# A change to a kernel

A Trainium2 kernel in raw Bass. Each change is traced through the code before it is run; then its result is given, and at the end why.

## The inputs

From the reference program:

~~~python
D_MODEL = 1024
BATCH = 1
SEQ = 256
DEPTH = 1
SB_HEADS = 8
SB_HEAD_DIM = 64
MLA_HEADS = 8
QK_NOPE_DIM = 64
QK_ROPE_DIM = 32
V_HEAD_DIM = 64
Q_LORA_RANK = 256
KV_LORA_RANK = 128
SB_WIDTH = SB_HEADS * SB_HEAD_DIM
MLA_WIDTH = MLA_HEADS * V_HEAD_DIM
D_MIX = SB_WIDTH + MLA_WIDTH
IN_COLS = 3 * SB_WIDTH + Q_LORA_RANK + KV_LORA_RANK + QK_ROPE_DIM
D_FF = 2816
CONV_WIDTH = 3
PLE_DIM = 256
Q_BLOCK = 128
ROPE_THETA = 10000.0
NORM_EPS = 1e-6
MAX_POS_OFFSET = 4096
CHUNK = 64
D_MIX_2 = D_MODEL
C_CONV = D_MIX_2 // 4
CONV_WIDTH_2 = 31
N_HEADS = 8
HEAD_DIM = 64
D_ATT = N_HEADS * HEAD_DIM
D_Q_LAT = 256
D_KV_LAT = 128
IDX_HEADS = 8
IDX_DIM = 64
TOPK_MAX = 256
C_POOL = D_MIX_2 // 4
POOL_WINDOWS = (2, 4, 8, 16)
POOL_GROUP = C_POOL // 4
N_GROUPS = 4
EXPERTS_PER_GROUP = 8
N_EXPERTS = N_GROUPS * EXPERTS_PER_GROUP
D_EXPERT = 512
MOE_BLOCK = 128
EPS = 1e-6
IN_SPLITS = (C_CONV, C_CONV, D_Q_LAT, D_KV_LAT, IDX_HEADS * IDX_DIM, IDX_DIM, IDX_HEADS, C_POOL)
def setup_inputs(seed=0):
    out = dict(first_inputs(seed))
    for name, value in second_inputs(seed + 1).items():
        if name != "x":
            out[name + "_2"] = value
    return out
def setup_inputs(seed=0):
    import zlib
    import numpy as np
    out = dict(_drawn_inputs(seed))
    spreads = {}
    factors = {'conv_b': 6.183,
     'g_ple_gate': 5.526,
     'b_ple_gate': 8.0,
     'norm1_g_2': 8.0,
     'conv_b_2': 52.749,
     'conv_ln_g_2': 8.0,
     'conv_ln_b_2': 50.986,
     'q_norm_g_2': 8.0,
     'kv_norm_g_2': 8.0,
     'w_uq_2': 3.159,
     'w_uk_2': 3.061,
     'pool_scale_2': 5.623,
     'norm2_g_2': 5.33,
     'router_g_b_2': 8.0,
     'router_e_b_2': 8.0}
    for name, (base, spread) in spreads.items():
        noise = np.random.default_rng([zlib.crc32(name.encode()), seed]).standard_normal(out[name].shape)
        drawn = base * np.exp(spread * noise) if base else spread * noise
        out[name] = __import__('jax').numpy.asarray(drawn.astype(out[name].dtype))
    for name, factor in factors.items():
        out[name] = (out[name] * factor).astype(out[name].dtype)
    return out
~~~

## The kernel

This version passes the check below. Parts that the changes do not touch are left out, as marked.

~~~python
import math
import itertools
import concourse.bass as bass
from concourse import mybir
from contextlib import ExitStack
import numpy as np
F32 = mybir.dt.float32
F32R = mybir.dt.float32r
I32 = mybir.dt.int32
ALU = mybir.AluOpType
ACT = mybir.ActivationFunctionType
AX = mybir.AxisListType
S = 256
NE = 32
GROUPS = NE // 4
# ... lines 16 to 52 left out
class Signal:
    def __init__(self, sem, step=1):
        self.sem, self.step, self.value, self.final, self.at = sem, step, 0, 0, {}
    def __getitem__(self, key):
        return (self.sem, self.at[key]) if key in self.at or Program.counted else None
class Issue:
    def __init__(self, ins):
        self.ins = ins
    def then_inc(self, signal, *key):
        signal.value += signal.step
        signal.at[key[0] if len(key) == 1 else key] = signal.value
        if self.ins is not None:
            self.ins.then_inc(signal.sem, signal.step)
        return (signal.sem, signal.value)
class Program:
# ... lines 68 to 70 left out
    def wait_ge(self, *marks):
        for mark in marks:
            if mark is None:
                continue
            sem, value = mark
            if value > self.passed.get(id(sem), 0):
                self.passed[id(sem)] = value
                if self.e is not None:
                    self.e.wait_ge(sem, value)
# ... lines 80 to 85 left out
    def copy(self, o, i, scale=1.0):
        return Issue(self.e and self.e.activation(o, i, ACT.Copy, scale=scale))
# ... lines 88 to 97 left out
    def scalar_tensor_tensor(self, o, a, s, b, op0, op1):
        return Issue(self.e and self.e.scalar_tensor_tensor(out=o, in0=a, scalar=s, in1=b, op0=op0, op1=op1))
# ... lines 100 to 115 left out
    def dma_start(self, o, i):
        return Issue(self.e and self.e.dma_start(o, i))
def build(nc, A, out):
    with ExitStack() as ctx:
        def sb(name, shape, dt=F32):
            return ctx.enter_context(nc.sbuf_tensor(name, shape, dt))
        def sem(name):
# ... lines 123 to 132 left out
        sq = sb("sq", [128, 2048])
# ... lines 134 to 136 left out
        ar = sb("ar", [128, 17408])
# ... lines 138 to 143 left out
        ps = ctx.enter_context(nc.psum_tensor("ps", [128, 8, 512], F32))
        made = {}
        def signals(name):
            made[name] = tuple(Signal(sem(f"{e}_{name}")) for e in ("pe", "act", "dve", "pool"))
# ... lines 148 to 153 left out
        pe_wo, act_wo, dve_wo, pool_wo = signals("wo")
# ... lines 155 to 162 left out
        pe_exp, act_exp, dve_exp, pool_exp = signals("exp")
        pe_end, act_end, dve_end, pool_end = signals("end")
        ring_in = [Signal(sem(f"ring{i}_in"), 16) for i in range(RING)]
        landed = {n: Signal(sem(f"{n}_in"), 16) for n in (
            ["x0", "x2", "x4", "w0", "w1", "w2", "w4", "w6", "cols", "con", "rcount", "k4", "pos", "p", "brow", "crow"]
            + ["more3", "more6", "more7", "more8", "more9", "again17", "again18", "last0", "last1", "last2", "last3", "last4"])}
        stored = Signal(sem("stored"), 16)
        over_pe, over_act, over_dve = (Signal(sem(f"over_{e}")) for e in ("pe", "act", "dve"))
        over_in = [Signal(sem(f"over_ring{i}"), 16) for i in range(RING)]
        over_stored = Signal(sem("over_stored"), 16)
# ... lines 173 to 185 left out
        def bank(b, lo=0, hi=512):
            return ps[:, b, lo:hi]
# ... lines 188 to 278 left out
        YB = (4, 5, 6, 7)
# ... lines 280 to 314 left out
        G2ROW, FROW = 5888, 6912
# ... lines 316 to 322 left out
        part8, whole = misc[:, 16:32], misc[:, 32:38]
        END = GROUPS - 1
# ... lines 325 to 346 left out
        def last_place(i):
            return PLACE["exps", 12 * END + (8, 9, 10, 10, 11, 11, 11)[i]] * SLOT + (0, 0, 0, 2048, 0, 2048, 3072)[i]
# ... lines 349 to 354 left out
        def tensor(pe):
# ... lines 356 to 362 left out
            def idle_products(n, b):
                for _ in range(n):
                    pe.matmul(bank(b, 256, 384), ident, ident, True, True)
# ... lines 366 to 369 left out
            def mod_half(j, kk, *free):
                mod_slot(j, *free, parts=(kk,))
            def mod_slot(j, *free, parts=(0, 1)):
                b = 4 if j > 7 else 5
                pe.wait_ge(loaded("modw", j), pool_mod["cond", j // 10], *free)
                for kk in parts:
                    k = 2 * (j % 4) + kk
                    for q in range(4):
                        t = pe.matmul(ps[32 * q:32 * q + 32, b, :], ar[:, cond + 32 * k:cond + 32 * k + 32],
                                      slot("modw", j)[:, 2048 * kk + 512 * q:2048 * kk + 512 * q + 512],
                                      (j, kk) in ((4, 0), (8, 0), (10, 0)), (j, kk) in ((7, 1), (9, 1), (11, 1)))
                if kk:
# ... lines 382 to 400 left out
            column_sums(0, [(tile(sq, k), act_in["sq", k // 4]) for k in range(8)]).then_inc(pe_in, "sums")
# ... lines 402 to 447 left out
            stick_scores(0, act_in["root"], dve_in["rcol"])
# ... lines 449 to 491 left out
            for i in range(4):
                b = (4, 5, OB[1], OB[0])[i]
                pe.wait_ge(loaded("wqkv", 0), *((act_lat["root", 0], act_lat["root", 1]), (), (act_lat["v", 0],), (act_stick["o", 0],))[i])
# ... lines 495 to 552 left out
            pe.wait_ge(act_wo["sums", 0])
# ... lines 554 to 561 left out
            values("mla", 2, mla_p[0], vm, act_wo["root", 0])
            values("mla", 3, mla_p[1], vm)
            mod_total(0)
            def out_products(j, n, ks):
                o = bank(2 * j + n)
                for k in ks:
                    _, wh, wl = wo_part(n, k)
                    xh, xl = (fr[:, x + S * k + 128 * j:x + S * k + 128 * j + 128] for x in OX)
                    pe.wait_ge(act_wo["hi", n, k], act_wo["x_hi", k])
# ... lines 571 to 573 left out
                    pe.wait_ge(pool_wo["lo", n, k] if ("lo", n, k) in POOL_WO else dve_wo["lo", n, k])
                    pe.matmul(o, xh, wl, False, k == 7).then_inc(pe_wo, j, n, k)
            pe.wait_ge(act_soft["mla", "turned", 3])
            for n in range(2):
                for j in range(2):
                    out_products(j, n, range(4))
                    if (j, n) == (0, 0):
                        pe.wait_ge(dve_mod["mod", 0])
                        column_sums(5, [(tile(sq, k), act_wo["osq", k // 2]) for k in range(4)]).then_inc(pe_wo, "sums", 1)
                        pe.wait_ge(act_wo["sums", 1])
                        pe.matmul(half(5, 1), ones, sd[:, 1, :], True, True).then_inc(pe_wo, "total", 1)
            for n in range(2):
                for j in range(2):
                    out_products(j, n, range(4, 8))
            def to_features(name, TB, tokens=(0, 1), apart=False):
                for j in tokens:
                    pe.wait_ge(dve_joint[name, "dg", j], dve_joint[name, "mt", j, 1])
                    for k in range(8):
                        b, o = ((2 + k // 2, 128 * (k % 2)) if j else (k // 4, 128 * k % 512)) if apart else (k // 2, (k % 2) * S + 128 * j)
                        t = pe.matmul(bank(TB[b], o, o + 128), mt[:, 1024 * j + 128 * k:1024 * j + 128 * k + 128],
                                      dg[:, 128 * j:128 * j + 128], True, True)
                        if k % 2:
                            t.then_inc(pe_joint, name, "turn", j, k // 2)
            def token_sums(name, b, *free):
                pe.wait_ge(*free)
                column_sums(b, [(tile(sq, k), act_joint[name, "xsq", k // 2]) for k in range(8)]).then_inc(pe_joint, name, "sums")
            def token_columns(name, b):
                pe.wait_ge(act_joint[name, "sums"])
                for j in range(2):
                    t = pe.matmul(ps[:, b, S + j:S + j + 1], sd[:, 0, 128 * j:128 * j + 128], ones[:, 0:1], True, True)
# ... lines 604 to 611 stand in the diff
            for j in range(11):
                for k in range(8):
                    wh, wl = weight_place(8 * j + k)
                    pe.wait_ge((pool_up if ("lo", j, k) in POOL_UP else dve_up)["lo", j, k])
                    if j == 0:
                        pe.wait_ge(act_up["x_hi", k])
                    for m in range(4):
                        if k == 0 and m % 2 == 0:
                            pe.wait_ge(dve_up["conv", j - 2, m // 2] if j > 1 else
                                       (dve_mod["mod", 1] if m // 2 else dve_mod["sum", 1]) if j else dve_joint["mix", "x", 7])
                        o, c = half(up_bank(j, m // 2), m % 2), slice(128 * m, 128 * m + 128)
                        xh, xl = tile(fr, k, XH), tile(fr, k, XL)
                        pe.matmul(o, wh[:, c], xh, k == 0 and m % 2 == 0, False)
                        if j:
                            pe.matmul(o, wh[:, c], xl, False, False)
                        t = pe.matmul(o, wl[:, c], xh, False, j > 0 and k == 7)
                    if j == 0:
                        pe.wait_ge(dve_up["x_lo", k])
                        for m in range(4):
                            o, c = half(up_bank(j, m // 2), m % 2), slice(128 * m, 128 * m + 128)
                            t = pe.matmul(o, wh[:, c], tile(fr, k, XL), False, k == 7)
                    t.then_inc(pe_up, j, k)
            def down(f, j, n):
                wh, wl = weight_place(DOWN_ORDER.index((f, n)))
                fh, fl = (fr[:, o + S * f + 128 * j:o + S * f + 128 * j + 128] for o in (FH, FL))
                o = bank(DB[j, n])
                pe.wait_ge(dve_down["lo", f, n], pool_up["f_lo", f // 2])
                if f == 0:
                    pe.wait_ge(act_joint["mix", "rroot"], dve_up["h", 7], dve_joint["mix", "x", 3])
                pe.matmul(o, fh, wh, f == 0, False)
# ... lines 642 to 686 left out
            idle_products(10, 5)
# ... lines 688 to 690 left out
            idle_products(3, 5)
# ... lines 692 to 695 left out
            idle_products(7, 5)
# ... lines 697 to 760 left out
            pe.wait_ge(dve_conv["r", 0], act_conv["root", 0])
            turned_over(5, misc[:, 118:120]).then_inc(pe_conv, "over", 0)
            pe.wait_ge(dve_conv["r", 1], act_conv["root", 1])
# ... lines 764 to 790 left out
            pe.wait_ge(dve_conv["r", 2], act_conv["root", 2])
# ... lines 792 to 795 left out
            def mix_product(o, b, i, kk, n, last):
                t = pe.matmul(o, slot("wout2", i // 2)[:, kk * 512 + 256 * (i % 2) + 128 * n:kk * 512 + 256 * (i % 2) + 128 * n + 128],
                              tile(yT, kk), b not in started, last)
# ... lines 799 to 834 left out
            for kk in (0, 1, 6, 7, 2, 3):
                mix_product(bank(6, 0, S), 6, 2, kk, 0, False)
            def wout2_tile(k, ks):
                b, o = place[k]
                for kk in ks:
                    t = mix_product(bank(b, o, o + S), b, k // 2, kk, k % 2, kk == ks[-1])
# ... lines 841 to 863 left out
            def over_tokens(i):
                for c in range(4):
# ... lines 866 to 868 left out
                    pe.matmul(bank(YB[i], 128 * c, 128 * c + 128), xT[:, k * S + 128 * (i // 2):k * S + 128 * (i // 2) + 128], ident,
# ... lines 870 to 881 left out
            idle_products(3, 0)
            pe.wait_ge(dve_route["M"], act_route["root"])
# ... lines 884 to 902 left out
                            pe.wait_ge(act_route["h", 1])
                        if p == 2:
                            pe.wait_ge(dve_route["mxc"], dve_exp["x", 0, 4] if k % 2 else None)
                        t = pe.matmul(bank(b, c, c + 128), yT[:, 1024 * j + 128 * k:1024 * j + 128 * k + 128], choice(S_, 0)[:, j, :],
                                      j == 0, j == 1)
                    t.then_inc(pe_exp, "gather", 0, k)
            idle_products(2, 0)
            first_gather(0)
            pe.wait_ge(dve_route["key"])
            pe.matmul(ps[:, rk, 64:96], ones, M[:, 0, :], False, False)
            pe.matmul(ps[:, rk, 64:96], ones, M[:, 1, :], False, True).then_inc(pe_route, "count")
            def spread_row(i, c, free):
                for n in range(2):
                    pe.wait_ge(*free[n])
                    for k in range(4 * n, 4 * n + 4):
                        t = pe.matmul(bank(2 + n, 128 * (k % 4), 128 * (k % 4) + 128), c[:, k:k + 1].broadcast_to([128, 128]), ident,
                                      True, True)
                    t.then_inc(pe_exp, "row", i, n)
            def x_ready(g, k):
                if g:
                    return ((act_exp["x", g, 7],) if k // 4 else (dve_exp["x", g, 3],))
                return tuple((act_exp if i in (1, 3, 7) else dve_exp)["x", 0, i] for i in (k - k % 2, k - k % 2 + 1))
            for g in range(GROUPS):
                x0 = 1024 * (g % 2)
                for m in range(2):
                    for s in range(4):
                        j = 12 * g + 4 * m + s
                        for p in {1: (2,), 2: (3,)}.get(j, ()):
                            first_gather(p)
                        if j in (2, 3):
# ... lines 933 to 938 stand in the diff
                            if k == 0 and g == 0 and m == 0:
                                pe.wait_ge(dve_route["lg", 1])
                            for q in range(4):
                                t = pe.matmul(ps[32 * q:32 * q + 32, m, :], sq[:, x0 + 128 * k + 32 * q:x0 + 128 * k + 32 * q + 32],
                                              expert(j, 2048 * kk + 512 * q, 512), k == 0, k == 7)
                            t.then_inc(pe_exp, "slot", j, kk)
                            if j == 0 and kk == 0:
                                first_gather(1)
                if g == 0:
# ... lines 948 to 953 stand in the diff
                t.then_inc(pe_exp, "aT", g)
                pe.wait_ge(pool_exp["weighed", g, 1])
                for j in range(2):
                    t = pe.transpose(ps[:, 1, 128 * j:128 * j + 128], choice(SG, g)[:, j, :], ident)
                t.then_inc(pe_exp, "st", g)
                if g == END:
                    break
                pe.wait_ge(act_exp["aT", g], *((act_exp["row", 0, 1],) if g == 0 else (dve_exp["x", g + 1, 3],)))
                for k in range(4):
                    j = 12 * g + 8 + k
                    pe.wait_ge(expert_in(j))
                    for n in range(2):
                        for q in range(4):
                            t = pe.matmul(ps[32 * q:32 * q + 32, 2 + n, :], ar[:, aT + 128 * k + 32 * q:aT + 128 * k + 32 * q + 32],
                                          expert(j, 1024 * q + 512 * n, 512), k == 0, k == 3)
                    t.then_inc(pe_exp, "slot", j)
                for n in range(2):
                    pe.wait_ge(dve_exp["st", g], dve_exp["y", g, n])
                    for j in range(2):
                        pe.matmul(bank(YB[2 * j + n]), ar[:, st + 128 * j:st + 128 * j + 128], ar[:, ysb + 512 * n:ysb + 512 * n + 512],
                                  False, False).then_inc(pe_exp, "sum", g, j, n)
                if g == 0:
                    gather(1, 0)
# ... lines 977 to 982 stand in the diff
                pe.wait_ge(dve_end["y", i])
                for j in range(2):
                    o = ps[:, YB[2 * j + lo // 512], lo % 512:lo % 512 + n]
                    pe.wait_ge(act_end["sq", j, i - 1] if i in (1, 4, 5) else None)
                    pe.matmul(o, ar[:, st + 128 * j:st + 128 * j + 128], ar[:, ysb + lo:ysb + lo + n],
                              False, True).then_inc(pe_end, "sum", j, i)
            def end_products(i):
                n = END_PARTS[i][1]
                pe.wait_ge(loaded("exps", 12 * END + 8 + i) if i < 2 else landed[f"last{i - 2}"]["all"],
                           dve_end["y", i - 2] if i > 1 else None)
                b = 2 + i % 2
                for k in range(4):
                    for q in range(4):
                        o = last_place(i) + column_place(i, q, k)
                        t = pe.matmul(ps[32 * q:32 * q + 32, b, 0:n], ar[:, aT + 128 * k + 32 * q:aT + 128 * k + 32 * q + 32],
# ... lines 998 to 1003 stand in the diff
            end_products(2)
            end_products(3)
            end_sum(2)
            end_sum(3)
            for i in (4, 5, 6):
                end_products(i)
                if i > 4:
                    end_sum(i - 1)
            end_sum(6)
        def scalar(act):
            def row_root(o, i, dim):
                return act.activation(o, i, ACT.Sqrt, bias=eps, scale=1.0 / dim)
            def rounded(name, k, signal):
                src, hi, _ = part(name, k)
                act.wait_ge(landed["k4"]["all"] if name == "k" and k > 3 else loaded("win", part_src[name][0]))
                act.copy(hi, src).then_inc(signal, "hi", name, k)
            for i in range(2):
                act.wait_ge(*((landed["x0"]["all"], landed["x2"]["all"]) if i == 0 else (landed["x4"]["all"],)))
                act.activation(sq[:, 1024 * i:1024 * i + 1024], xT[:, 1024 * i:1024 * i + 1024], ACT.Square).then_inc(act_in, "sq", i)
                for k in range(4 * i, 4 * i + 4):
                    act.wait_ge(dve_in["h", k])
                    act.copy(tile(x_hi, k), tile(hT, k)).then_inc(act_in, "x_hi", k)
            act.wait_ge(landed["cols"]["all"])
            act.activation(silu_c, col("c", 0, 8), ACT.Silu).then_inc(act_mod, "silu")
            for k in range(6):
                if k == 5:
                    act.wait_ge(dve_in["pos"])
                rounded("k", k, act_in)
            act.wait_ge(pe_in["sums"])
            act.copy(sd[:, 0, :], half(0, 0)).then_inc(act_in, "sums")
            act.wait_ge(pe_in["total"], dve_in["eps"])
            row_root(sd[:, 0, :], half(0, 1), 32 * 1024).then_inc(act_in, "root")
# ... lines 1036 to 1078 left out
            for i, dim in enumerate((256, 128)):
                act.wait_ge(pe_lat["norm", i])
                row_root(sd[:, i, :], half(4 + i, 0), dim).then_inc(act_lat, "root", i)
# ... lines 1082 to 1114 left out
            def out_rounded(n, k):
# ... lines 1116 to 1120 left out
                act.copy(hi, src).then_inc(act_wo, "hi", n, k)
            def out_input(k):
                act.wait_ge(dve_wo["norm", k])
                act.copy(tile(fr, k, OX[0]), tile(hT, k)).then_inc(act_wo, "x_hi", k)
            def mla_out(p):
                o = oT[:, 1024 + 512 * p:1536 + 512 * p]
                act.wait_ge(pe_soft["mla", "values", 2 * p + 1])
                t = act.copy(o, bank(OB[p])).then_inc(act_wo, "o", p)
                act.wait_ge(t)
                act.activation(sq[:, 512 * p:512 * p + 512], o, ACT.Square).then_inc(act_wo, "osq", p)
            def group_sums(g):
                act.wait_ge(pe_wo["sums", g])
                act.copy(sd[:, g, :], half(5 if g else 7, 0)).then_inc(act_wo, "sums", g)
            def group_root(g):
                act.wait_ge(pe_wo["total", g])
                row_root(sd[:, g, :], half(5 if g else 7, 1), 32 * 512).then_inc(act_wo, "root", g)
# ... lines 1137 to 1174 left out
            def token_root(name, j):
                act.wait_ge(dve_joint[name, "total", j])
                row_root(fac[:, 2 + j:3 + j], fac[:, j:j + 1], 1024).then_inc(act_joint, name, "root", j)
# ... lines 1178 to 1333 left out
            for i, (b, dim, c) in enumerate(((5, 256, 116), (6, 128, 120))):
                act.wait_ge(pe_conv["norm", i])
                row_root(misc[:, c:c + 2], ps[:, b, 0:2], dim).then_inc(act_conv, "root", i)
# ... lines 1337 to 1346 left out
            row_root(misc[:, 124:126], ps[:, 3, 0:2], 256).then_inc(act_conv, "root", 2)
# ... lines 1348 to 1378 left out
            row_root(misc[:, 112:114], ps[:, ST, S:S + 2], 1024).then_inc(act_route, "root")
# ... lines 1380 to 1391 left out
                act.wait_ge(pe_exp["gather", g, 7], pe_exp["slot", 12 * (g - 2) + 7, 1] if g > 1 else None)
                for k in range(4, 8):
                    modulated(g, k, ps[:, 3, 128 * (k - 4):128 * (k - 4) + 128])
            def row(i, o):
                for n in range(2):
                    act.wait_ge(pe_exp["row", i, n])
                    act.copy(ar[:, o + 512 * n:o + 512 * n + 512], bank(2 + n)).then_inc(act_exp, "row", i, n)
            act.wait_ge(dve_conv["gc"])
            for k in (1, 3, 7):
                act.wait_ge(pe_exp["gather", 0, k])
                modulated(0, k, bank(3, 0, 128))
            for g in range(GROUPS):
                act.wait_ge(pe_exp["slot", 12 * g + 3, 1], dve_exp["av", g - 1] if g else None, pe_exp["slot", 12 * g - 1] if g else None)
                act.activation(ar[:, sl:sl + 512], W1, ACT.Silu).then_inc(act_exp, "silu", g)
                if g == 0:
                    row(0, G2ROW)
                act.wait_ge(pe_exp["aT", g])
                act.copy(ar[:, aT:aT + 512], bank(0)).then_inc(act_exp, "aT", g)
                if g < END:
                    gathered(g + 1)
                if g == 2:
                    row(1, FROW)
            act.tables("sqrt_and_others")
            for e, (i, lo, n) in enumerate(END_SQUARES):
                for j in range(2):
                    act.wait_ge(pe_end["sum", j, i])
                    act.activation(hT[:, 1024 * j + lo:1024 * j + lo + n], ps[:, YB[2 * j + lo // 512], lo % 512:lo % 512 + n], ACT.Square,
                                   accum_out=part8[:, 8 * j + e:8 * j + e + 1]).then_inc(act_end, "sq", j, i)
            for j in range(2):
                act.wait_ge(dve_end["total", j])
# ... lines 1422 to 1429 stand in the diff
                dve.wait_ge(ready)
                dve.tensor_tensor(lo, src, hi.bitcast(F32), ALU.subtract).then_inc(signal, "lo", name, k)
            dve.memset(misc[:, 0:1], EPS).then_inc(dve_in, "eps")
            dve.memset(yT[:, 0:256], 0.0).then_inc(dve_in, "zeros")
            for i in range(2):
                for k in range(4 * i, 4 * i + 4):
                    dve.wait_ge(landed[("x0", "x0", "x2", "x2", "x4", "x4", "x4", "x4")[k]]["all"])
                    dve.tensor_scalar(tile(hT, k), tile(xT, k), g_pre_mix[:, k:k + 1], None, ALU.mult).then_inc(dve_in, "h", k)
                for k in range(4 * i, 4 * i + 4):
                    dve.wait_ge(act_in["x_hi", k])
                    dve.tensor_tensor(tile(x_lo, k), tile(hT, k), tile(x_hi, k).bitcast(F32), ALU.subtract).then_inc(dve_in, "x_lo", k)
            pf, kk = ar[R2, rt:rt + S], ar[R2, rt + S:rt + 2 * S]
            dve.wait_ge(landed["pos"]["all"])
            t = dve.tensor_copy(pf, pos_i[R2, :]).then_inc(dve_in, "pos")
            dve.wait_ge(t, landed["con"]["all"])
            t = dve.tensor_scalar(pf, pf, con[R2, CON["freq"][0]:CON["freq"][0] + 1], None, ALU.mult).then_inc(dve_in, "freq")
            for i, (add, dst) in enumerate(((0.0, sinT), (0.25, cosT))):
                o = ar[R2, dst:dst + S]
                dve.wait_ge(t)
                t = dve.tensor_scalar(kk, pf, 1.0 / (2 * math.pi), add, ALU.mult, ALU.add).then_inc(dve_in, "turns", i)
                dve.wait_ge(t)
                t = dve.tensor_scalar(kk, kk, MAGIC, MAGIC, ALU.add, ALU.subtract).then_inc(dve_in, "whole", i)
                dve.wait_ge(t)
                t = dve.scalar_tensor_tensor(o, kk, -C1, pf, ALU.mult, ALU.add).then_inc(dve_in, "less1", i)
                dve.wait_ge(t)
                t = dve.scalar_tensor_tensor(o, kk, -C2, o, ALU.mult, ALU.add).then_inc(dve_in, "less2", i)
                dve.wait_ge(t)
                t = dve.scalar_tensor_tensor(o, kk, -C3, o, ALU.mult, ALU.add).then_inc(dve_in, "less3", i)
                dve.wait_ge(t)
                t = dve.tensor_scalar(o, o, add * 2 * math.pi, 3.1415925, ALU.add, ALU.min).then_inc(dve_in, "below", i)
# ... lines 1460 to 1463 left out
            dve.wait_ge(act_in["root"])
# ... lines 1465 to 1510 left out
            for i in range(2):
                dve.wait_ge(act_lat["root", i])
# ... lines 1513 to 1564 left out
            def out_rest(n, k):
                src, hi, lo = wo_part(n, k)
                dve.wait_ge(act_wo["hi", n, k])
                dve.tensor_tensor(lo, src, hi.bitcast(F32), ALU.subtract).then_inc(dve_wo, "lo", n, k)
            def out_input(k):
                hi, lo = (tile(fr, k, o) for o in OX)
                dve.wait_ge(act_wo["x_hi", k])
                dve.tensor_tensor(lo, tile(hT, k), hi.bitcast(F32), ALU.subtract).then_inc(dve_wo, "x_lo", k)
            def group_factor(g):
                dve.wait_ge(act_wo["root", g])
                dve.reciprocal(rb[:, g, :], sd[:, g, :]).then_inc(dve_wo, "r", g)
            def group_norm(k):
                g = k // 4
                dve.wait_ge(dve_wo["r", g], act_stick["osq", 1] if g == 0 else act_wo["osq", 1])
# ... lines 1579 to 1618 left out
            def token_diagonal(name, j):
                dve.wait_ge(act_joint[name, "root", j])
# ... lines 1621 to 1804 left out
            for i, c in enumerate((116, 120)):
                dve.wait_ge(act_conv["root", i])
# ... lines 1807 to 1818 left out
            dve.wait_ge(act_conv["root", 2])
# ... lines 1820 to 1841 left out
            dve.wait_ge(act_route["root"])
# ... lines 1843 to 1907 left out
            t = dve.tensor_tensor(denom, denom, gs, ALU.mult).then_inc(dve_route, "both")
# ... lines 1909 to 1916 left out
            for g in range(GROUPS):
                if 0 < g < END:
                    choose(g + 1)
                dve.wait_ge(pe_exp["slot", 12 * g + 7, 1], act_exp["silu", g], pe_exp["aT", g - 1] if g else None)
                dve.tensor_tensor(ar[:, av:av + 512], ar[:, sl:sl + 512], W2_, ALU.mult).then_inc(dve_exp, "av", g)
                if 0 < g < END:
                    gathered(g + 1)
                dve.wait_ge(pe_exp["st", g], pe_exp["sum", g - 1, 1, 1] if g else None)
                dve.tensor_copy(ar[:, st:st + S], bank(1, 0, S)).then_inc(dve_exp, "st", g)
                if g == END:
                    break
                dve.wait_ge(pe_exp["slot", 12 * g + 11], act_exp["row", 0, 1])
                for n in range(2):
                    o = 512 * n
                    dve.tensor_tensor(ar[:, ysb + o:ysb + o + 512], bank(2 + n), ar[:, G2ROW + o:G2ROW + o + 512], ALU.mult).then_inc(dve_exp, "y", g, n)
                if g == 0:
                    gathered(1)
            for i, (lo, n) in enumerate(END_PARTS):
                y = ar[:, ysb + lo:ysb + lo + n]
                dve.wait_ge(pe_end["y", i], pe_exp["sum", END - 1, 1, 1])
                dve.tensor_tensor(y, ps[:, 2 + i % 2, 0:n], ar[:, G2ROW + lo:G2ROW + lo + n], ALU.mult).then_inc(dve_end, "y", i)
                if i == 3:
                    dve.wait_ge(act_exp["row", 1, 1], pe_exp["slot", 12 * END + 7, 1])
                    for j in range(2):
                        dve.wait_ge(act_end["sq", j, 1])
                        dve.tensor_tensor(sq[:, 1024 * j:1024 * j + 512], bank(YB[2 * j]), ar[:, FROW:FROW + 512], ALU.mult).then_inc(dve_end, "gain", j)
            for j in range(2):
                dve.wait_ge(act_end["sq", j, 6])
                dve.reduce(whole[:, j:j + 1], part8[:, 8 * j:8 * j + 5], ALU.add).then_inc(dve_end, "total", j)
            for j in range(2):
# ... lines 1947 to 1955 stand in the diff
            t = pool.affine_select(cmv, 0, [[0, 2], [-1, 128]], 1, OUTSIDE).then_inc(pool_in, "cm")
            def spread_cond(i, t, *free):
                c = ar[:, cond:cond + 256]
                pool.wait_ge(t, *free)
                t = pool.memset(c, 0.0).then_inc(pool_mod, "clear", i)
                pool.wait_ge(t, act_mod["silu"])
                return pool.tensor_copy(by(c, 32)[:, :, 0], silu_c).then_inc(pool_mod, "cond", i)
            def strict(x, name, i, t, ready):
                for h in range(2):
                    o = x[:, 384 * h:384 * h + 384].rearrange("p (c t) -> p c t", t=128)[:, 0:3:2, :]
                    pool.wait_ge(t, ready)
                    t = pool.affine_select(o, -1, [[0, 2], [1, 128]], -1, 0.0).then_inc(pool_stick, name, i)
                return t
            t = spread_cond(0, t)
            for i in range(2):
                t = strict(pair(sB, i), "keep", i, t, dve_stick["soft", i])
            pool.wait_ge(t, dve_lat["kr_norm"])
            t = pool.tensor_copy(ar[R, km:km + 2048].rearrange("p (h t) -> p h t", t=S),
                                 ar[R, rt:rt + S].rearrange("p (o t) -> p o t", o=1).broadcast_to([32, 8, S])).then_inc(pool_lat, "kr")
            for i in range(2):
                t = strict(pair(wT, i), "w", i, t, act_stick["w", i])
            for i in range(2, 4):
                t = strict(pair(sB, i), "keep", i, t, dve_stick["soft", i])
            for i in range(2, 4):
                t = strict(pair(wT, i), "w", i, t, act_stick["w", i])
            def rest(signal, key, src, hi, lo, t, ready):
                pool.wait_ge(t, ready)
                return pool.tensor_tensor(lo, src, hi.bitcast(F32), ALU.subtract).then_inc(signal, *key)
            for n, k in ((0, 2), (1, 5), (1, 7)):
                t = rest(pool_wo, ("lo", n, k), *wo_part(n, k), t, act_wo["hi", n, k])
# ... lines 1986 to 2067 left out
        def sync(sp):
            for n, o, i in (("x0", xg[:, 0:520], A["xg"][:, 0:520]),
# ... lines 2070 to 2074 left out
                sp.dma_start(o, i).then_inc(landed[n], "all")
            def ring_load(name, j):
                n = {("win", 3): 3584, ("wqkv", 0): 3072, ("wdown", 5): 2048, ("wple", 0): 2048, ("win2", 3): 2048,
                     ("wsm2", 0): 3104}.get((name, j), SLOT)
                if name == "exps" and j in (12, 13, 14):
                    for h in range(2):
                        sp.wait_ge(*used(*BEFORE[name, j], h))
                        sp.dma_start(slot(name, j)[:, 2048 * h:2048 * h + 2048],
                                     A[name][j][:, 2048 * h:2048 * h + 2048]).then_inc(ring_in[PLACE[name, j]], name, j, h)
                    return
                if (name, j) == ("modw", 5):
                    sp.wait_ge(pe_in["q", 7])
                elif (name, j) in BEFORE:
                    sp.wait_ge(*used(*BEFORE[name, j]))
                if (name, j) == ("win", 1):
                    n = 2048
                    sp.dma_start(slot(name, j)[:, 0:n], A[name][j][:, 0:n]).then_inc(ring_in[PLACE[name, j]], name, j, 0)
                    sp.dma_start(slot(name, j)[:, n:SLOT], A[name][j][:, n:SLOT]).then_inc(landed["k4"], "all")
                    return
                sp.dma_start(slot(name, j)[:, 0:n], A[name][j][:, 0:n]).then_inc(ring_in[PLACE[name, j]], name, j, 0)
            def more_load(j, name, *free, places=(0, 8)):
                lo = 0
                sp.wait_ge(*free)
                for i, o in enumerate(more[j]):
                    n = o.shape[1]
                    if places[0] <= i < places[1]:
                        sp.dma_start(o, A["exps"][j][:, lo:lo + n]).then_inc(landed[name], "all")
                    lo += n
            for name, j in STREAM[:-2]:
                if (name, j) == ("wple", 0):
                    sp.wait_ge(pe_up[10, 7])
                    sp.dma_start(ar[:, pT:pT + 512], A["pT"]).then_inc(landed["p"], "all")
                    sp.dma_start(ar[:, brow:brow + 1024], A["brow"]).then_inc(landed["brow"], "all")
                ring_load(name, j)
                if (name, j) == ("wqkv", 0):
                    sp.dma_start(con[:, rco:rco + 512], A["con"][:, rco:rco + 512]).then_inc(landed["rcount"], "all")
                if (name, j) == ("wup", 2):
                    sp.wait_ge(pe_joint["mix", "sums"])
                    sp.dma_start(sq[:, 0:1024], A["crow"]).then_inc(landed["crow"], "all")
                if (name, j) == ("exps", 4):
                    more_load(3, "more3", pe_conv["qu", 1], dve_in2["glu"])
                elif (name, j) == ("exps", 5):
                    more_load(8, "more8", dve_in2["mask"], pool_conv["pm"], places=(0, 2))
                    more_load(7, "more7", pe_out2["pool", 1], pe_out2["rbias"], pe_soft["dsa", "values", 3], act_out2["at", 0], act_out2["at", 1],
                              dve_conv["tap", 30, 1], pool_conv["pm"], pool_conv["rwg"], dve_out2["rbias"], act_out2["pool", 1])
                    more_load(8, "more8", places=(2, 3))
                    for i in (9, 6):
                        more_load(i, f"more{i}")
                elif (name, j) == ("exps", 16):
                    for i in (17, 18):
                        more_load(i, f"again{i}", *used("exps", i - 9))
            j = 12 * END + 10
            sp.wait_ge(*used(*BEFORE["exps", j]))
            for i, lo, n in ((2, 0, 2048), (3, 2048, 2048), (4, 4096, 2048), (5, 6144, 1024), (6, 7168, 1024)):
                if i == 4:
                    j = 12 * END + 11
# ... lines 2131 to 2139 stand in the diff
            o = grow + S * (ex % 2)
            return ar[0:32, o:o + S]
        def over_wide(ex):
            o = gbc + S * (ex % 2)
            return ar[:, o:o + S]
        def over_act_tile(ex, m):
            o = oa + 1024 * (ex % 2) + S * m
            return ar[:, o:o + S]
        def over_x(n, c):
            o = S * (4 * (n % 2) + c) + 128 * (n // 2)
            return hT[:, o:o + 128]
        def over_sync(sp):
            for ex in range(NE):
                for s in range(12):
                    n = 12 * ex + s
                    sp.wait_ge(over_pe[("slot",) + divmod(n - RING, 12)] if n >= RING else None)
                    o = SLOT * (n % RING)
                    sp.dma_start(ring[:, o:o + SLOT], A["exps"][12 * (ex // 4) + s]).then_inc(over_in[n % RING], ex, s)
            for j in range(2):
                sp.wait_ge(over_dve["out", j, 0], over_dve["out", j, 1])
                sp.dma_start(out[:, 1024 * j:1024 * j + 1024], sq[:, 1024 * j:1024 * j + 1024]).then_inc(over_stored, "all")
        def over_tensor(pe):
            pe.wait_ge(over_dve["G"])
            for j in range(2):
                t = pe.transpose(ps[0:32, 0, 128 * j:128 * j + 128], G[:, j, :], ident)
            t.then_inc(over_pe, "gT")
            pe.wait_ge(over_act["gT"])
            for n in range(4):
                for c in range(4):
                    t = pe.transpose(ps[:, n, 128 * c:128 * c + 128], yT[:, 512 * n + 128 * c:512 * n + 128 * c + 128], ident)
                t.then_inc(over_pe, "y", n)
            for ex in range(NE):
# ... lines 2172 to 2174 left out
                for s in range(8):
                    b, i = 2 * (s // 4), (12 * ex + s) % RING
                    pe.wait_ge(over_in[i][ex, s], over_act["wide", ex], over_act["silu", ex - 1, 3] if ex else None)
                    for m in range(4):
                        for kk in range(2):
                            k, o = 2 * (s % 4) + kk, i * SLOT + 2048 * kk + 512 * q + 128 * m
                            t = pe.matmul(half(b + m // 2, m % 2), ring[:, o:o + 128], tile(hT, k), k == 0 and m % 2 == 0, k == 7)
                    t.then_inc(over_pe, "slot", ex, s)
                for c in range(4):
                    i = (12 * ex + 8 + c) % RING
                    pe.wait_ge(over_in[i][ex, 8 + c], over_act["kept", 3])
                    for m in range(8):
# ... lines 2187 to 2191 left out
                        for f, n, o in places:
                            o += i * SLOT
                            t = pe.matmul(half(YB[mo // 2], mo % 2)[f:f + n, :], ring[:, o:o + n], over_act_tile(ex, k),
# ... lines 2195 to 2197 left out
            for j in range(2):
                for n in range(2):
                    b, o = YB[2 * j + n], kept + 1024 * j + 512 * n
# ... lines 2201 to 2205 left out
        def over_scalar(act):
            for i, b in enumerate(YB):
# ... lines 2208 to 2222 left out
            for j in range(2):
                for n in range(2):
                    act.wait_ge(over_pe["sum", 1, 1], over_dve["clear", j])
                    act.activation(hT[:, 1024 * j + 512 * n:1024 * j + 512 * n + 512], bank(YB[2 * j + n]), ACT.Square,
                                   accum_out=part8[:, 8 * j + n:8 * j + n + 1]).then_inc(over_act, "sq", j, n)
            act.wait_ge(over_dve["total"])
            act.activation(whole[:, 2:4], whole[:, 0:2], ACT.Sqrt, bias=eps, scale=1.0 / 1024).then_inc(over_act, "root")
        def over_vector(dve):
# ... lines 2231 to 2242 left out
            for m in range(8):
                dve.tensor_scalar(tile(xT, m), half(YB[m // 2], m % 2), mod[:, 40 + m:41 + m], None, ALU.mult).then_inc(over_dve, "gain")
# ... lines 2245 to 2247 left out
            t = dve.reduce(whole[:, 0:2], part8.rearrange("p (j i) -> p j i", i=8)[:, :, 0:5], ALU.add).then_inc(over_dve, "total")
            dve.wait_ge(t, over_act["root"])
            t = dve.reciprocal(whole[:, 4:6], whole[:, 2:4]).then_inc(over_dve, "recip")
            dve.wait_ge(t, stored["out", 1])
            for j in range(2):
                for n in range(2):
                    o = 1024 * j + 512 * n
                    dve.scalar_tensor_tensor(sq[:, o:o + 512], bank(YB[2 * j + n]), whole[:, 4 + j:5 + j],
                                             ar[:, FROW + 512 * n:FROW + 512 * n + 512], ALU.mult, ALU.mult).then_inc(over_dve, "out", j, n)
        engines = ((tensor, over_tensor), (scalar, over_scalar), (vector, over_vector), (gpsimd, None), (sync, over_sync))
        stages = [x for name in ("in", "stick", "lat", "mod", "soft", "wo", "joint", "up", "down", "gate", "in2", "conv", "out2", "route",
                                 "exp", "end") for x in made[name]]
        overs = [over_pe, over_act, over_dve, over_stored] + over_in
        def when_flagged(p, over):
            e = p.e
            p.wait_ge(dve_route["flag"])
            if e is None:
                over(p)
                return
            reg = e.alloc_register()
            e.reg_load(reg, flag[0:1, 0:1])
            with e.If_ne(reg, 0):
                for x in stages:
                    if x.final:
                        e.wait_ge(x.sem, x.final)
                over(p)
                e.wait_ge(over_stored.sem, over_stored.final)
        Program.counted = False
        for main, over in engines:
            p = Program(None)
            main(p)
            if over is not None:
                when_flagged(p, over)
        for x in stages + overs + ring_in + list(landed.values()) + [stored]:
            x.final, x.value = x.value, 0
        Program.counted = True
        block = ctx.enter_context(nc.Block())
        @block.sync
        def _(e):
# ... lines 2287 to 2293 stand in the diff
            tensor(p)
            when_flagged(p, over_tensor)
        @block.vector
        def _(e):
            p = Program(e)
            vector(p)
            when_flagged(p, over_vector)
        @block.scalar
        def _(e):
            p = Program(e)
            scalar(p)
            when_flagged(p, over_scalar)
        @block.gpsimd
        def _(e):
            gpsimd(Program(e))
def _feat(a):
    t, k = a.shape
    return np.ascontiguousarray(a.T.reshape(k // 128, 128, t).transpose(1, 0, 2).reshape(128, -1))
def _rows(w):
    k, n = w.shape
    return w.reshape(k // 128, 128, n).transpose(1, 0, 2)
def _slots(parts):
    out = np.zeros((len(parts), 128, SLOT), np.float32)
    for i, w in enumerate(parts):
        x = _rows(w).reshape(128, -1)
        out[i, :, :x.shape[1]] = x
    return out
def lay_out(I):
    L = {k: np.asarray(v) for k, v in I.items()}
    for k in L:
# ... lines 2324 to 2423 left out
~~~

## The check

Each version is built for the chip and then run in the instruction-level simulator with its race detector on. The run must end, and the outputs must be finite and agree with the reference within bounds. A version can fail by a data race, a semaphore race, a deadlock, NaN or inf, wrong values, a read of memory that it has not written, or a refusal by the build. The simulator fills memory that was never written with NaN and refuses most reads of bytes that still belong to an earlier tile.

## Change 1, to the kernel above

~~~diff
--- before.py
+++ after.py
@@ -604,8 +604,12 @@
                 t.then_inc(pe_joint, name, "cols")
             pe.wait_ge(act_wo["o", 1])
             to_features("mix", (6, 7, 0, 1))
+            pe.wait_ge(act_wo["root", 1])
+            idle_products(2, 5)
             token_sums("mix", 2, dve_joint["mix", "mt", 1, 0])
+            idle_products(3, 5)
             token_columns("mix", 2)
+            idle_products(3, 5)
             pe.wait_ge(dve_joint["mix", "rrecip"])
             turned_over(3, misc[:, 118:120]).then_inc(pe_joint, "mix", "over")
             mod_total(1, act_wo["root", 1])
@@ -933,6 +937,8 @@
                             over_tokens(j - 2)
                         for kk in range(2):
                             k = 2 * s + kk
+                            if g == END and 4 * m + s > 1 and kk == 0:
+                                idle_products(16, 2)
                             pe.wait_ge(expert_in(j))
                             if m == 0:
                                 pe.wait_ge(*x_ready(g, k))
@@ -948,6 +954,8 @@
                     spread_row(0, mod[:, 40:48], ((act_exp["x", 0, 7], dve_exp["x", 0, 6]), ()))
                 elif g < END:
                     gather(g + 1, 0)
+                if g == END:
+                    idle_products(4, 3)
                 pe.wait_ge(dve_exp["av", g])
                 for k in range(4):
                     t = pe.transpose(ps[:, 0, 128 * k:128 * k + 128], ar[:, av + 128 * k:av + 128 * k + 128], ident)
@@ -977,6 +985,7 @@
                 gather(g + 1, 1)
                 if g == 2:
                     spread_row(1, col("final_g", 0, 8), ((dve_exp["x", 3, 3],), (act_exp["x", 3, 7],)))
+            idle_products(3, 3)
             pe.wait_ge(act_exp["aT", END], dve_exp["st", END])
             def end_sum(i):
                 lo, n = END_PARTS[i]
@@ -998,6 +1007,7 @@
                                       ring[:, o:o + n], k == 0, k == 3)
                 t.then_inc(pe_end, "y", i)
             end_products(0)
+            idle_products(12, 3)
             end_products(1)
             end_sum(0)
             end_sum(1)
@@ -1422,8 +1432,10 @@
                 row_root(whole[:, 2 + j:3 + j], whole[:, j:j + 1], 1024).then_inc(act_end, "root", j)
             for j in range(2):
                 act.wait_ge(dve_end["recip", j], dve_end["gain", 1])
-                o = sq[:, 1024 * j:1024 * j + 512]
-                act.copy(o, o, whole[:, 4 + j:5 + j]).then_inc(act_end, "out", j)
+                for i in range(2 - j):
+                    n = 512 if j else 256
+                    o = sq[:, 1024 * j + n * i:1024 * j + n * i + n]
+                    act.copy(o, o, whole[:, 4 + j:5 + j]).then_inc(act_end, "out", j, i)
         def vector(dve):
             def rest(signal, name, k, ready):
                 src, hi, lo = part(name, k)
@@ -1947,9 +1959,11 @@
                 dve.wait_ge(act_end["root", j])
                 t = dve.reciprocal(whole[:, 4 + j:5 + j], whole[:, 2 + j:3 + j]).then_inc(dve_end, "recip", j)
                 dve.wait_ge(t)
-                o = 1024 * j + 512
-                dve.scalar_tensor_tensor(sq[:, o:o + 512], bank(YB[2 * j + 1]), whole[:, 4 + j:5 + j], ar[:, FROW + 512:FROW + 1024],
-                                         ALU.mult, ALU.mult).then_inc(dve_end, "out", j)
+                for i in range(2 - j):
+                    n = 512 if j else 256
+                    o = 512 + n * i
+                    dve.scalar_tensor_tensor(sq[:, 1024 * j + o:1024 * j + o + n], bank(YB[2 * j + 1], n * i, n * i + n), whole[:, 4 + j:5 + j],
+                                             ar[:, FROW + o:FROW + o + n], ALU.mult, ALU.mult).then_inc(dve_end, "out", j, i)
         def gpsimd(pool):
             t = pool.memset(cm, 0.0).then_inc(pool_in, "zero")
             pool.wait_ge(t)
@@ -2131,9 +2145,12 @@
                     sp.wait_ge(*used(*BEFORE["exps", j]))
                 o, lo = last_place(i), lo % SLOT
                 sp.dma_start(ring[:, o:o + n], A["exps"][j][:, lo:lo + n]).then_inc(landed[f"last{i - 2}"], "all")
-            for j in range(2):
-                sp.wait_ge(act_end["out", j], dve_end["out", j])
-                sp.dma_start(out[:, 1024 * j:1024 * j + 1024], sq[:, 1024 * j:1024 * j + 1024]).then_inc(stored, "out", j)
+            for i in range(2):
+                sp.wait_ge(act_end["out", 0, i], dve_end["out", 0, i])
+                o, x = (v[:, 0:1024].rearrange("p (h c) -> p h c", c=512)[:, :, 256 * i:256 * i + 256] for v in (out, sq))
+                sp.dma_start(o, x).then_inc(stored, "out", 0, i)
+            sp.wait_ge(act_end["out", 1, 0], dve_end["out", 1, 0])
+            sp.dma_start(out[:, 1024:2048], sq[:, 1024:2048]).then_inc(stored, "out", 1)
         gT, grow, gbc, oa, osl, kept = 1024, 1536, 2048, 2560, 4608, 7936
         gTt = ar[0:32, gT:gT + S]
         def over_row(ex):
@@ -2287,7 +2304,7 @@
             p = Program(e)
             sync(p)
             when_flagged(p, over_sync)
-            e.wait_ge(stored.sem, 32)
+            e.wait_ge(stored.sem, stored.final)
         @block.tensor
         def _(e):
             p = Program(e)
~~~

### Trace

1. The diff, in order.
- Joint section of `tensor`: a wait on `act_wo["root", 1]`, then `idle_products` of 2, 3 and 3 into bank 5, columns 256:384.
- Expert loop: at `g == END`, from the third gate/up slot on, 16 idle products into bank 2 before each `kk == 0` product.
- Same group: 4 idle products into bank 3 before the `av` wait.
- After the group loop: 3 idle products into bank 3 before the `aT` wait.
- Between `end_products(0)` and `(1)`: 12 idle products into bank 3.
- `scalar`: the `j = 0` scaling of `sq` is cut into two 256-column pieces, and the keys gain an index.
- `vector`: the same cut for the upper half of token tile 0, reading bank `YB[1]` and `FROW`.
- `sync`: three stores instead of two, and the final wait becomes `stored.final`.

2. The idle product is `pe.matmul(bank(b, 256, 384), ident, ident, True, True)`. Its output is 128 fp32 columns inside one bank, and its operands are those of existing calls, so it is legal. The Trainium skill's PSUM page says a first matmul clears `has_written` for the whole bank in the quadrants it writes. Each call therefore needs two facts: no open accumulation in the bank, and no live data in the columns it writes or concurrent reader in the bank.

3. Joint section, bank 5. Its printed earlier uses are mod slots 4 to 7 and group sum 1. Before the sum, PE runs `pe.wait_ge(dve_mod["mod", 0])`, after mod slots 4..7 closed at `(7, 1)`. Group 1 then writes both halves. ScalarE copies `half(5, 0)`, and `group_root(1)` reads `half(5, 1)`. The new wait is on exactly that root. Mod slots 8 and above go to bank 4, so their sum is untouched.

4. Could the earlier wait on `act_wo["root", 1]` deadlock? `out_products(j, n, range(4, 8))` already waits on `act_wo["x_hi", k]` for k 4..7. `x_hi` follows `dve_wo["norm", k]`, which needs `dve_wo["r", 1]`, which needs `act_wo["root", 1]`. PE has therefore passed that event before the new line, and the wait costs nothing.

5. Does anything else use bank 5 between the three calls? `to_features("mix", (6, 7, 0, 1))` writes 6, 7, 0 and 1. `token_sums` and `token_columns` use bank 2, and `turned_over(3, ...)` names bank 3. `mod_total(1, ...)` follows all three calls and its body is left out. Its free condition is the root of bank 5, which fits a bank idle until then. No printed consumer touches bank 5 in that span.

6. Expert loop, first the constants: `NE = 32`, so `GROUPS = 8` and `END = 7`. The condition holds for g = 7 with 4m+s = 2..7, six times, 96 products into bank 2. The row copies of `spread_row(1, ...)`, read by `row(1, FROW)` from banks 2 and 3, belong to g = 2. Could they still be pending? At g = 3 PE waits `dve_exp["av", 3]`, whose producer waits `act_exp["silu", 3]`, which ScalarE issues after `row(1, FROW)`. That read ended four groups earlier.

7. Bank 2 at g = 7. The last writers are gather half 0 for g = 7 and the down products of g = 6. PE waited `dve_exp["x", 7, 3]` before the down products. It then waited `dve_exp["y", 6, 0]` and `["y", 6, 1]` before the g = 6 sums, so VectorE has finished reading bank 2. `gather(7, 1)` follows; ScalarE reads k 4..7 from `ps[:, 3, ...]`, so that half is in bank 3. During g = 7 the gate/up products accumulate in banks 0 and 1 (`ps[..., m, :]`), and `YB` is 4..7. The inserted products interrupt the m = 0 group in bank 0 without touching its bits.

8. Bank 3 at g = 7. `idle_products(4, 3)` stands after both m loops. For m = 0 and k >= 4, `x_ready(7, k)` gives `act_exp["x", 7, 7]`, the last ScalarE read of bank 3. VectorE's last read of it was `y` of (6, 1), waited at g = 6. The bank is free. It stays free for the following 3 products, since aT uses bank 0 and st uses bank 1.

9. The end products. Part 0 writes bank 2 and `dve` reads bank 2 for `y` 0. The 12 idle products write bank 3 before `end_products(1)`, whose k = 0 matmul starts its own group. A VectorE read of bank 2 beside a PE write of bank 3 is two banks, so no collision. Parts 2 onward are unchanged and wait `dve_end["y", i - 2]`.

10. Output pieces, ScalarE. j = 0 has n = 256 and i = 0, 1: `sq` 0:256 and 256:512. j = 1 has n = 512 and i = 0 only: 1024:1536. All were written by the `gain` ops, and `dve_end["gain", 1]` is still waited, as is `recip` j for the scale.

11. Output pieces, VectorE. j = 0: o = 512 and 768, bank 5 columns 0:256 and 256:512, `FROW` +512 and +768. j = 1: o = 512, bank `YB[3]` 0:512, `sq` 1536:2048. The `dve.wait_ge(t)` on the reciprocal stays ahead of both. Each op has one PSUM tensor input. Bank 5's last Square is ordered by the total and root waits.

12. Stores. For i = 0 the rearranged view takes columns 0:256 and 512:768, made by `("out", 0, 0)` on both engines. For i = 1 it takes 256:512 and 768:1024, made by `("out", 0, 1)`. The later dim steps 512 elements inside a partition, within its row. The third store covers 1024:2048 after `("out", 1, 0)`. Together they cover all 2048 columns once.

13. `stored` now reaches 48. Could an intermediate value be misread? The overlapping DMAs share one semaphore, which the Trainium skill's DMA page warns about for intermediate counts. The waits are `stored.final` and `stored["out", 1]`; the last store keeps key `("out", 1)`, value 48. Both are the full total, which needs every increment. `stored` is in the list that sets `final`, before the block is emitted.

14. The changed keys of `act_end` and `dve_end` `out` are read in the printed code only by the changed sync lines. The overflow branch waits each stage's `final`, which is counted afresh.

15. Forecast: the riskiest new access is the bank 2 write during g = 7. The wait on `dve_exp["y", 6, 0]`, with `dve_exp["x", 7, 3]` before it, closes it. For bank 3, `act_exp["x", 7, 7]` closes it. No failing step was found; what remains is the unprinted use of bank 5 around the joint section.

Verdict before the run: it passes the check (chance of passing: 88 in 100).

### Result

The version passed the check. It also gave the right result on a Trainium2 chip.

## Why change 1 passed

A near version failed with a data race:

~~~text
PsumBankConflict: PSUM bank conflict (core 0): PE WRITE(ps) and the earlier Activation READ(ps) both use PSUM bank 3, partitions 0-31, and nothing orders them: the earlier instruction is Activation instruction #559 and engine PE is only synchronized with Activation instructions through #555.
Prior Instruction I-12649 : ACT Activation out=[dt.float32@sq_set+1920:[[2048, 128], [1, 128]]] in=[dt.float32@ps_set+1920:[[4096, 128], [1, 128]], dt.float32@misc_set+287:[[304, 128], [1, 1]], dt.float32@misc_set+55:[[304, 128], [1, 1]], 0] func=ActivationFunctionType.Identity  update:S[act_exp]++1
[cut]
~~~

From that version to this one:

~~~diff
--- before.py
+++ after.py
@@ -939,5 +939,5 @@
                             k = 2 * s + kk
                             if g == END and 4 * m + s > 1 and kk == 0:
-                                idle_products(16, 3)
+                                idle_products(16, 2)
                             pe.wait_ge(expert_in(j))
                             if m == 0:
~~~

The fragile place is `idle_products(16, 2)`, which stands ahead of `pe.wait_ge(*x_ready(g, k))`. At g = 7, s = 2 it runs before PE waits for `act_exp["x", 7, 7]`. ScalarE may then still be reading gather half 1 from bank 3. The near version wrote bank 3 there, and its message shows the unordered read: `ps_set+1920` is bank 3, column 384, and `sq_set+1920` is 1024 + 128·7, so it is feature tile k = 7 of group 7. PE was synchronized with Activation only through #555, and the read is #559. The message names no PE instruction; the call at s = 2, kk = 0 is the likely one.

Bank 2 is already free. In g = 6 PE waits `dve_exp["x", g + 1, 3]` before the down products, so gather half 0 of group 7 has been read. It then waits `dve_exp["y", g, n]` for both n, so the down result in bank 2 has been read. Nothing printed uses bank 2 again until `end_products(0)`, and the gate/up sums accumulate in banks 0 and 1.

The later `idle_products(4, 3)` may use bank 3, because the k ≥ 4 trips have waited `act_exp["x", 7, 7]` by then. The rule that two engines may not touch one bank and quadrant unordered comes from the message and the Trainium skill's PSUM page.

The trace in hindsight. Step 7 decided it: `dve_exp["x", 7, 3]` and the two `y` waits free bank 2, and it placed the pending ScalarE reads in bank 3. Step 8 rightly found bank 3 free after both m loops.

Step 3 is false where it says of bank 5 "Its printed earlier uses are mod slots 4 to 7 and group sum 1". The `(4, 5, OB[1], OB[0])[i]` loop also uses bank 5 at i = 1, and ScalarE reads `half(4 + i, 0)` there at i = 1 for the latent norm.

Steps 3 and 5 rest partly on left-out lines: the producer of `dve_mod["mod", 0]` and the body of `mod_total`. The checker's pass settles the doubt about bank 5 in the joint section for that check, and the chip gave the right result.

To carry over. When filler matmuls are put ahead of a wait in a loop, check the chosen PSUM bank's last reader against the waits PE has already passed at the first trip, not against the wait that follows the filler.
